# A change to a kernel

A Trainium2 kernel in Tile. Each change is traced through the code before it is run; then its result is given, and at the end why.

## The inputs

From the reference program:

~~~python
D_MODEL = 2048
BATCH = 1
SEQ = 256
DEPTH = 1
DEC_BATCH = 8
DEC_SEQ = 8
PAST_LEN = 2048
PAGE_SIZE = 128
W_A = D_MODEL // 2
HEAD_A = 64
H_A = W_A // HEAD_A
LORA_W = 64
LORA_A = 64
W_B = D_MODEL // 2
DK_B = 128
H_B = W_B // DK_B
DV_B = W_B // H_B
SHIFT_W = 3 * W_A + LORA_W + LORA_A
OFF_ZA = SHIFT_W
OFF_QB = OFF_ZA + W_A
OFF_FB = OFF_QB + W_B
OFF_IB = OFF_FB + W_B
OFF_ZB = OFF_IB + W_B
OFF_GA = OFF_ZB + W_B
OFF_GB = OFF_GA + D_MODEL
P_TOTAL = OFF_GB + D_MODEL
GLA_CHUNK = 16
NORM_EPS = 1e-6
GN_EPS = 64e-5
MAX_INPUT_GATE = 1.0 - 1e-6
kernel_name = "rwkv7_hgrn2_gated_hybrid_step"
_drawn_inputs = setup_inputs
def setup_inputs(seed: int = 0) -> dict:
    key = jax.random.key(seed)
    ks = jax.random.split(key, 24)
    f32 = jnp.float32
    def nrm(k, shape, s):
        return jax.random.normal(k, shape, f32) * s
    return {
        "x_prompt": nrm(ks[0], (BATCH, SEQ, D_MODEL), 1.0),
        "x_sample": nrm(ks[1], (DEC_BATCH, DEC_SEQ, D_MODEL), 1.0),
        "state_rwkv": nrm(ks[2], (DEPTH, DEC_BATCH, H_A, HEAD_A, HEAD_A), 0.3),
        "state_hgrn": nrm(ks[3], (DEPTH, DEC_BATCH, H_B, DK_B, DV_B), 0.3),
        "state_shift": nrm(ks[4], (DEPTH, DEC_BATCH, SHIFT_W), 1.0),
        "norm_g": 1.0 + nrm(ks[5], (DEPTH, D_MODEL), 0.05),
        "w_in": nrm(ks[6], (DEPTH, D_MODEL, P_TOTAL), D_MODEL ** -0.5),
        "shift_mu": jax.random.uniform(ks[7], (DEPTH, SHIFT_W), f32),
        "rwkv_w0": -0.5 + nrm(ks[8], (DEPTH, W_A), 0.5),
        "rwkv_w2": nrm(ks[9], (DEPTH, LORA_W, W_A), 0.5 * LORA_W ** -0.5),
        "rwkv_a0": nrm(ks[10], (DEPTH, W_A), 0.1),
        "rwkv_a2": nrm(ks[11], (DEPTH, LORA_A, W_A), 0.5 * LORA_A ** -0.5),
        "rwkv_k_k": 0.85 + nrm(ks[12], (DEPTH, W_A), 0.05),
        "rwkv_k_a": 1.0 + nrm(ks[13], (DEPTH, W_A), 0.05),
        "rwkv_r_k": nrm(ks[14], (DEPTH, H_A, HEAD_A), 0.1),
        "rwkv_ln_w": 1.0 + nrm(ks[15], (DEPTH, W_A), 0.05),
        "rwkv_ln_b": nrm(ks[16], (DEPTH, W_A), 0.01),
        "hgrn_lb_logits": nrm(ks[17], (DEPTH, W_B), 0.1),
        "hgrn_norm_g": 1.0 + nrm(ks[18], (DEPTH, DV_B), 0.05),
        "proj_a": nrm(ks[19], (DEPTH, W_A, D_MODEL), W_A ** -0.5),
        "proj_b": nrm(ks[20], (DEPTH, W_B, D_MODEL), W_B ** -0.5),
        "w_out": nrm(ks[21], (DEPTH, D_MODEL, D_MODEL), D_MODEL ** -0.5),
        "final_norm_g": 1.0 + nrm(ks[22], (D_MODEL,), 0.05),
    }
def setup_inputs(seed=0):
    import zlib
    import numpy as np
    out = dict(_drawn_inputs(seed))
    spreads = {}
    factors = {'state_hgrn': 5.254,
     'rwkv_k_k': 22.469,
     'rwkv_ln_w': 3.862,
     'rwkv_ln_b': 36.145,
     'hgrn_norm_g': 4.028}
    for name, (base, spread) in spreads.items():
        noise = np.random.default_rng([zlib.crc32(name.encode()), seed]).standard_normal(out[name].shape)
        drawn = base * np.exp(spread * noise) if base else spread * noise
        out[name] = __import__('jax').numpy.asarray(drawn.astype(out[name].dtype))
    for name, factor in factors.items():
        out[name] = (out[name] * factor).astype(out[name].dtype)
    return out
~~~

## The kernel

This version passes the check below. Parts that the changes do not touch are left out, as marked.

~~~python
import math
from contextlib import ExitStack
import concourse.bass as bass
import concourse.tile as tile
from concourse import mybir
from concourse.masks import make_identity
from concourse._compat import with_exitstack
F32 = mybir.dt.float32
F32R = mybir.dt.float32r
U8 = mybir.dt.uint8
AF = mybir.ActivationFunctionType
ALU = mybir.AluOpType
PSUM = bass.MemoryType.PSUM
D = 2048
NP_ = 256
NS = 64
NT = NP_ + NS
NSEQ = 8
LS = 8
KT = D // 128
W_A = 1024
W_B = 1024
SHIFT_W = 3200
OFF_WD = 3072
OFF_ZA = 3200
OFF_QB = OFF_ZA + W_A
OFF_FB = OFF_QB + W_B
OFF_IB = OFF_FB + W_B
OFF_ZB = OFF_IB + W_B
OFF_GA = OFF_ZB + W_B
OFF_GB = OFF_GA + D
NORM_EPS = 1e-6
GN_EPS = 64e-5
MAX_GATE = 1.0 - 1e-6
C0 = math.exp(-0.5)
EXP_LN_SET = 6
NFILL = 4
BUFS = {"r": 1, "k": 1, "v": 1, "za": 2, "q": 2, "f": 2, "i": 1, "zb": 1}
class Op:
    __slots__ = ("eng", "fn", "args", "kw", "cost", "lat", "uses", "mode", "passes", "cols", "stream",
                 "succ", "npred", "ready", "rank", "block", "margin", "wait", "port", "hold", "dma", "n", "group")
def span_of(ap):
    dims = [tuple(x) for x in ap.ap]
    step, n = dims[0]
    p0, off = divmod(ap.offset, step)
    cols = {off}
    for st, cnt in dims[1:]:
        if st:
            cols = {c + st * j for c in cols for j in range(cnt)}
    m = 0
    for c in cols:
        m |= 1 << c
    return ap.tensor.name, p0, p0 + n, m
class Recorder:
    APART, MARGIN, WAIT, OVER = 10, 250, 6000, 130
    LAT = {"PE": 215, "V": 45, "S": 45, "G": 80, "Y": 0}
    def __init__(self, engines, is_big):
        self.real, self.ops, self.spans, self.is_big = engines, [], {}, is_big
        self.block, self.wait, self.group = None, 0, None
    def proxy(self, eng):
        rec, real = self, self.real[eng]
        class Proxy:
            def __getattr__(self, name):
                return lambda *a, **k: rec.add(eng, name, getattr(real, name), a, k)
        return Proxy()
    def add(self, eng, name, fn, args, kw):
        o = Op()
        o.eng, o.fn, o.args, o.kw, o.n = eng, fn, args, kw, len(self.ops)
        aps = [x for x in (*args, *kw.values()) if hasattr(x, "start_partition")]
        out = aps[0]
        free = 1
        for d in out.shape[1:]:
            free *= d
        o.uses = []
        for j, x in enumerate(aps):
            t_ = x.tensor
            if "DRam" in type(t_).__name__:
                continue
            key = (t_.name, x.offset, tuple(map(tuple, x.ap)))
            if key not in self.spans:
                self.spans[key] = span_of(x)
            o.uses.append((*self.spans[key], j == 0, bass.MemoryType.PSUM in str(x.space)))
        o.lat = self.LAT[eng]
        o.dma = "dma" in name
        o.mode = None
        o.block, o.group = self.block, self.group
        o.margin, o.wait = 0, self.wait
        two = sum(bass.MemoryType.PSUM not in str(x.space) for x in aps[1:] if tuple(x.shape[1:]) != (1,)) > 1
        o.hold = two and eng in "VG"
        o.port = two and eng == "V" or eng == "G" and "dma" not in name
        if eng == "PE":
            lhs, rhs = aps[1], aps[2]
# ... lines 93 to 110 left out
        elif eng == "V":
# ... lines 112 to 117 left out
            if name == "tensor_tensor_scan":
                o.cost = 2 * free / 0.96 + 157
        elif eng == "S":
            o.cost = (150 if name == "copy" else 200) + free / 1.2
            if name == "copy" and not o.uses[1][5]:
                o.cost += 40
            if any(tuple(x.shape[1:]) == (1,) and free > 1 for x in aps[1:]):
                o.cost += 60
        elif eng == "G":
            o.cost = 950 if "dma" in name else 95 + free * 0.88 if name == "memset" else 200 + free * 1.66
            if "dma" in name:
                o.lat = 4500
        else:
            o.cost, o.lat = 380, 5500
        self.ops.append(o)
        return o
    def link(self):
        writers, readers, preds = {}, {}, {}
        for o in self.ops:
            o.succ, pred = [], {}
            preds[o.n] = pred
            for name, p0, p1, m, wr, psum in o.uses:
                w = writers.setdefault(name, [])
                r = readers.setdefault(name, [])
                if psum:
                    hit = lambda u: u[1] > p0 and u[0] < p1 or u[3].eng == "PE" == o.eng
                else:
                    hit = lambda u: u[1] > p0 and u[0] < p1 and u[2] & m
                for u in w:
                    if hit(u):
                        pred[u[3].n] = u[3], not u[3].eng == "PE" == o.eng
                if wr or psum:
                    for u in r:
                        if hit(u):
                            pred.setdefault(u[3].n, (u[3], psum and u[3].eng != "PE" or u[3].dma))
            for name, p0, p1, m, wr, psum in o.uses:
                if wr:
                    for book in (writers, readers):
                        book[name] = [u for u in book.get(name, []) if not (u[0] >= p0 and u[1] <= p1
                                                                          and not u[2] & ~m)]
                    writers[name].append((p0, p1, m, o))
                else:
                    readers[name].append((p0, p1, m, o))
            pred.pop(o.n, None)
        groups = {}
        for o in self.ops:
            if o.group is not None:
                groups.setdefault(o.group, []).append(o)
        for members in groups.values():
            own = {o.n for o in members}
            shared = {}
            for o in members:
                for n, (q, data) in preds[o.n].items():
                    if n not in own:
                        shared[n] = q, data or shared.get(n, (q, False))[1]
            for o in members:
                preds[o.n].update(shared)
        for o in self.ops:
            o.npred = len(preds[o.n])
            for q, data in preds[o.n].values():
                q.succ.append((o, data))
        for o in reversed(self.ops):
            o.rank = o.cost + max((q.rank + (o.lat if data else 0) for q, data in o.succ), default=0)
        for members in groups.values():
            top = max(o.rank for o in members)
            for o in members:
                o.rank = top
    def order(self):
# ... lines 186 to 196 left out
        at = {}
# ... lines 198 to 200 left out
        def choose(e):
# ... lines 202 to 211 left out
            if e == "PE":
# ... lines 213 to 218 left out
                elif own:
                    pool = own
                elif part and (run_ >= self.APART and any(t_ - o.ready >= o.wait for o in part) or len(part) == len(can)):
                    pool = part
                else:
# ... lines 224 to 229 left out
            def worth(o):
                if o.block is None:
                    return (3 if e == "Y" else 1), o.rank
                slack = (at[o.block] - gone) * 147 + max(0, free["PE"] - t_)
                return (2 if slack < 4500 else 0), -o.n
# ... lines 235 to 263 left out
def hybrid_step(ctx, tc, x_prompt, x_sample, state_rwkv, state_hgrn, state_shift, norm_g, w_in,
# ... lines 265 to 268 left out
    V, S, G, T = nc.vector, nc.scalar, nc.gpsimd, nc.tensor
    S.add_instruction(mybir.InstLoadActFuncSet(
        name=nc.get_next_instruction_name(), act_func_set_id=EXP_LN_SET, ins=[], outs=[]))
    const = ctx.enter_context(tc.tile_pool(name="const", bufs=1))
    hpool = ctx.enter_context(tc.tile_pool(name="hpool", bufs=1))
    ypool = ctx.enter_context(tc.tile_pool(name="ypool", bufs=1))
    wpool = ctx.enter_context(tc.tile_pool(name="wpool", bufs=1))
    psm = ctx.enter_context(tc.tile_pool(name="psm", bufs=2, space=PSUM))
    rec = ExitStack()
    rconst = rec.enter_context(tc.tile_pool(name="rconst", bufs=1))
    def ctile(shape, name, dt=F32, pool=rconst):
        return pool.tile(shape, dt, name=name, tag=name)
    ident = ctile([128, 128], "ident", pool=const)
# ... lines 282 to 293 left out
    hhi = hpool.tile([128, KT, NT], F32R, name="hhi", tag="hi")
    hlo = hpool.tile([128, KT, NT], F32R, name="hlo", tag="lo")
    HS = [slice(0, 64), slice(64, 128)]
    MU, W0, A0, KK_, KA, RK, LW, LB, LG, HG, NG = 0, 25, 33, 41, 49, 57, 65, 73, 81, 89, 90
    def load(w, c0, k8):
        raw = wpool.tile([128, 8, 128], F32, name="raw", tag="raw", bufs=3)
        nc.sync.dma_start(raw, w[1024 * k8:1024 * k8 + 1024, c0:c0 + 128].rearrange("(k p) c -> p k c", p=128))
        return raw
    def weights(raw, n=1, sub=V):
        hi = wpool.tile([128, 8, 128], F32R, name="whi", tag="whi", bufs=3)
        lo = wpool.tile([128, 8, 128], F32R, name="wlo", tag="wlo", bufs=3)
        for j in range(n):
            ks = slice(8 * j // n, 8 * (j + 1) // n)
            S.copy(hi[:, ks], raw[:, ks])
            sub.tensor_sub(lo[:, ks], raw[:, ks], hi[:, ks].bitcast(F32))
        return hi, lo
    def project(dst, w, c0, nk, xhi, xlo, pre=()):
        for k8 in range(nk // 8):
            hi, lo = pre[k8] if k8 < len(pre) else weights(load(w, c0, k8))
            for q in range(8):
                k = 8 * k8 + q
                T.matmul(dst, hi[:, q, :], xhi[:, k, :], start=(k == 0), stop=False)
                T.matmul(dst, hi[:, q, :], xlo[:, k, :], start=False, stop=False)
                T.matmul(dst, lo[:, q, :], xhi[:, k, :], start=False, stop=(k == nk - 1))
                yield
    def run(gen):
        for _ in gen:
            pass
    win = w_in[0]
    def main(c0, post, pre=()):
        ps = psm.tile([128, 512], F32, name="mps", tag="m")
        yield from project(ps[:, :NT], win, c0, KT, hhi, hlo, pre)
        post(ps[:, :NT])
    with tc.tile_pool(name="start", bufs=1) as st, \
            tc.tile_pool(name="pst", bufs=6, space=PSUM) as pst:
        gq = st.tile([4, 512], F32, name="gq")
        nc.sync.dma_start(gq, norm_g.rearrange("o (r c) -> (o r) c", c=512))
        gb = st.tile([128, D], F32, name="gb")
        xts = []
        for j in range(3):
            xts.append((st.tile([128, D], F32, name=f"xt{j}"), 128 if j < 2 else 64))
# ... lines 335 to 339 left out
        wraw, whi, wlo = ([wpool.tile([128, 8, 128], dt, name=n, tag=n, bufs=3) for _ in range(3)]
                          for n, dt in (("raw", F32), ("whi", F32R), ("wlo", F32R)))
        def fetch(b_, c0, k8):
            nc.sync.dma_start(wraw[b_], win[1024 * k8:1024 * k8 + 1024, c0:c0 + 128]
                              .rearrange("(k p) c -> p k c", p=128))
        def divide(b_, n, sub):
            for j in range(n):
                ks = slice(8 * j // n, 8 * (j + 1) // n)
                S.copy(whi[b_][:, ks], wraw[b_][:, ks])
                sub.tensor_sub(wlo[b_][:, ks], wraw[b_][:, ks], whi[b_][:, ks].bitcast(F32))
            return whi[b_], wlo[b_]
        for k8 in range(2):
            fetch(k8, 128 * 24, k8)
        gr = st.tile([64, 512], F32R, name="gr")
        sel = st.tile([64, 4, 128], F32R, name="sel")
# ... lines 355 to 360 left out
        rows = st.tile([128, 128], F32, name="rows")
        G.memset(rows, 0.0)
        def row_dma(r0, n, src):
            nc.sync.dma_start(rows[r0:r0 + n, :], src)
        row_dma(MU, 25, shift_mu.rearrange("o (r c) -> (o r) c", c=128))
        for r0, t_ in ((W0, w0), (A0, a0), (KK_, k_k), (KA, k_a), (LW, ln_w), (LB, ln_b), (LG, lb_logits)):
# ... lines 367 to 369 left out
        ssr = st.tile([100, 2, 128], F32, name="ssr")
        nc.sync.dma_start(ssr, state_shift[0].rearrange("s (r c) -> (s r) c", c=128)
                          .rearrange("(j q) c -> q j c", j=2))
        fetch(2, 0, 0)
        id64 = ctile([128, 64], "id64")
        G.tensor_add(id64, ident[:, 0:64], ident[:, 64:128])
        def keep_ge(ap, pattern, base, cm, fill=0.0):
            G.affine_select(out=ap, in_=ap, pattern=pattern, compare_op=ALU.is_ge, fill=fill,
                            base=base, channel_multiplier=cm)
        id32 = ctile([128, 32], "id32")
        G.tensor_add(id32, id64[:, 0:32], id64[:, 32:64])
        low_ = HS[0]
        lvs = st.tile([128, 5, 32], F32, name="lvs")
        lvz = ctile([128, 5, 2, 32], "lvz")
        seqm = ctile([128, NSEQ], "seqm")
        mk_lv = {}
        V.memset(lvs[low_], 1.0)
        G.memset(seqm[low_], 1.0)
        for n, sz in enumerate((2, 4, 8, 16, 32)):
            mk_lv[sz] = lvz[:, n]
            lv = lvs[low_, n].rearrange("p (b s) -> p b s", s=sz)
            nb = 32 // sz
            keep_ge(lv, [[-2 * sz, nb], [0, sz]], 0, 1)
            keep_ge(lv, [[2 * sz, nb], [0, sz]], sz - 1, -1)
        keep_ge(seqm[low_], [[-8, 8]], 0, 1)
        keep_ge(seqm[low_], [[8, 8]], 7, -1)
        seq4 = ctile([128, 4], "seq4")
        V.memset(lvz[low_, :, 1], 0.0)
        V.memset(lvz[HS[1], :, 0], 0.0)
        G.tensor_copy(seqm[HS[1]], seqm[low_])
        mk = ctile([128, 3, 2, 64], "mk")
        V.memset(mk[:, 0:2], 1.0)
        for c_ in range(2):
# ... lines 403 to 408 left out
        mf = st.tile([32, 3, 32], F32, name="mf")
        mu8 = ctile([128, 3, 32], "mu8", U8)
        G.memset(mf, 1.0)
        for n, sz in enumerate((8, 8, 16)):
# ... lines 413 to 423 left out
        junk = st.tile([128, D], F32, name="junk")
        ssq = [st.tile([128, 2], F32, name=f"ssq{j}") for j in range(3)]
        def squares(j, hf=None):
            xt, n = xts[j]
            cs = slice(0, D) if hf is None else slice(1024 * hf, 1024 * hf + 1024)
            S.activation(junk[:n, cs], xt[:n, cs], AF.Square, accum_out=ssq[j][:n, hf or 0:(hf or 0) + 1])
        def scale(j):
            n = xts[j][1]
            t_ = ssq[j][:n, 0:1]
            S.activation(t_, t_, AF.Ln, scale=1.0 / D, bias=eps_n[:n])
            S.activation(t_, t_, AF.Exp, scale=-0.5)
        def gain(j, k4, w=1):
            xt, n = xts[j]
            cs = slice(512 * k4, 512 * (k4 + w))
            V.scalar_tensor_tensor(xt[:n, cs], xt[:n, cs], ssq[j][:n, 0:1], gb[:n, cs], op0=ALU.mult, op1=ALU.mult)
        def span(j, k4):
            w = 4 if j < 2 else 8
            return range(w * k4, w * k4 + w), slice(w * k4, w * k4 + w), slice(128 * j, 128 * j + xts[j][1])
        def turn(j, k4):
            xt, n = xts[j]
            ps = pst.tile([128, 512], F32, name="tps", tag="t")
            tps[j, k4] = ps.rearrange("p (k t) -> p k t", t=n)
            for q, k in enumerate(span(j, k4)[0]):
                T.transpose(tps[j, k4][:, q], xt[:n, 128 * k:128 * k + 128], ident[:n, :n])
        def high(j, k4):
            _, ks, tok = span(j, k4)
            S.copy(hhi[:, ks, tok], tps[j, k4])
        def low(j, k4):
            _, ks, tok = span(j, k4)
            V.tensor_sub(hlo[:, ks, tok], tps[j, k4], hhi[:, ks, tok].bitcast(F32))
        wps = psm.tile([128, 512], F32, name="wps", tag="m")
        def warm(n):
            for _ in range(n):
                T.matmul(wps[:, :256], ones[:, :128], ones, start=True, stop=True)
        tps = {}
        with tc.manual_schedule(engines={mybir.EngineType.PE, mybir.EngineType.Activation, mybir.EngineType.DVE,
                                        mybir.EngineType.Pool}):
            ones = st.tile([128, 256], F32R, name="ones")
# ... lines 462 to 472 left out
            for c_ in range(4):
                ps = pst.tile([128, 512], F32, name="gps", tag="t")
                T.matmul(ps, sel[:, c_], gr, start=True, stop=True)
                (V.tensor_copy if c_ % 2 else S.copy)(gb[:, 512 * c_:512 * c_ + 512], ps)
            yz = ctile([128, 2, 2, 2, 64], "yz")
            yd = ctile([128, 2, 2, 64], "yd")
# ... lines 479 to 518 left out
            first_ps = psm.tile([128, 512], F32, name="mps", tag="m")
            def first(part, k4):
                w, x = ((whi, hhi), (whi, hlo), (wlo, hhi))[part]
                for k_ in range(4 * k4, 4 * k4 + 4):
                    T.matmul(first_ps[:, :NT], w[k4 // 2][:, k_ % 8], x[:, k_], start=part == 0 and k_ == 0,
                             stop=part == 2 and k_ == KT - 1)
            def half(b_, hf):
                ks = slice(4 * hf, 4 * hf + 4)
                S.copy(whi[b_][:, ks], wraw[b_][:, ks])
                G.tensor_sub(wlo[b_][:, ks], wraw[b_][:, ks], whi[b_][:, ks].bitcast(F32))
# ... lines 529 to 564 left out
            ps = pst.tile([128, 512], F32, name="cps", tag="t")
            T.transpose(ps[:, :128], rows, ident)
            V.tensor_copy(cols, ps[:, :106])
            ps = pst.tile([128, 512], F32, name="sps", tag="t")
# ... lines 569 to 583 left out
    def bounds():
        V.tensor_scalar(neg, cols[:, W0:W0 + 16], -1.0, 0.0, op0=ALU.mult, op1=ALU.add)
        V.tensor_sub(lbt[:, 0, :], cols[:, LG:LG + 8], cols[:, LG:LG + 8])
        S.activation(lbt[:, 1, :], lbt[:, 0, :], AF.Exp)
        V.reciprocal(lbt[:, 2, :], lbt[:, 1, :])
        V.tensor_mul(lbt[:, 1, :], lbt[:, 1, :], lbt[:, 2, :])
        V.tensor_sub(lbt[:, 0, :], lbt[:, 1, :], lbt[:, 1, :])
        V.tensor_scalar(omlb, lbt[:, 0, :], -1.0, 1.0, op0=ALU.mult, op1=ALU.add)
    def sigm(out, in_, bias=0.0, sign=1.0):
        S.activation(out, in_, AF.Exp, scale=-sign, bias=bias)
        S.activation(out, out, AF.Ln, bias=1.0)
        S.activation(out, out, AF.Exp, scale=-1.0)
    ya = ypool.tile([128, 8, NT], F32, name="ya", tag="ya")
    yb = ypool.tile([128, 8, NT], F32, name="yb", tag="yb")
    sga = ypool.tile([128, max(NFILL, 1), NT], F32, name="sga", tag="sga")
    pa = rec.enter_context(tc.tile_pool(name="pa", bufs=1))
    pb = rec.enter_context(tc.tile_pool(name="pb", bufs=1))
    psa = rec.enter_context(tc.tile_pool(name="psa", bufs=1, space=PSUM))
    psb = rec.enter_context(tc.tile_pool(name="psb", bufs=1, space=PSUM))
    psy = rec.enter_context(tc.tile_pool(name="psy", bufs=1, space=PSUM))
    rings = {}
    def ring(pool, tag, shape, bufs, dt, size, clear=False):
        if (pool.name, tag) not in rings:
            n_ = size or math.prod(shape[1:])
            rings[pool.name, tag] = [0, [pool.tile([128, n_], dt, name=f"{tag}_{j}", tag=f"{tag}_{j}")
                                         for j in range(bufs)]]
            for t_ in rings[pool.name, tag][1]:
                if clear:
                    G.memset(t_ if dt == F32 else t_.bitcast(F32), 0.0)
        r_ = rings[pool.name, tag]
        t_ = r_[1][r_[0] % len(r_[1])]
        r_[0] += 1
        t_ = t_[:shape[0], :math.prod(shape[1:])]
        if len(shape) == 2:
            return t_
        names = "abcdef"[:len(shape) - 1]
        return t_.rearrange(f"p ({' '.join(names)}) -> p {' '.join(names)}", **dict(zip(names, shape[1:])))
    SIZES = {"uK": 384, "uS": 384, "uE": 384, "uA": 320, "uB": 384, "uQ": 320, "big": 512, "s0t": 512, "v": 384,
             "w1": 384, "w2": 320, "w3": 320, "ks": 128, "ket": 256, "o": NT}
    CLEAR = {"uB", "uE", "ys", "rhs", "rhs2", "k3", "vm", "w1", "vt", "att", "attc", "az", "rz"}
    def at(name, shape=(128, NT), tag=None, bufs=1, dt=F32):
        tag = tag or name
        return ring(pa, tag, list(shape), bufs, dt, SIZES.get(tag), tag in CLEAR)
    def bt(name, shape=(128, NT), tag=None, bufs=1, dt=F32):
        tag = tag or name
        return ring(pb, tag, list(shape), bufs, dt, SIZES.get(tag), tag in CLEAR)
    def aps(name="aps"):
        return ring(psa, "a", [128, 512], 3, F32, None)
    def bps(name="bps"):
        return ring(psb, "b", [128, 512], 2, F32, None)
    def parts(src, tile_=at):
        hi, lo = tile_("rh", tag="rh" if tile_ is at else "vm", dt=F32R), tile_("rl", dt=F32R)
        S.copy(hi, src)
        V.tensor_sub(lo, src, hi.bitcast(F32))
        return hi, lo
    def sums(ps, mat, hi_lo):
        for j, x in enumerate(hi_lo):
            T.matmul(ps, mat, x, start=j == 0, stop=j == 1)
    def shifted(idx, dst, ps):
        p = at("pad", (128, 329))
        sm = p[:, 257:329].rearrange("p (s i) -> p s i", i=9)
# ... lines 645 to 656 left out
    def d_tail(d):
        return d[:, 256:328].rearrange("p (s i) -> p s i", i=9)[:, :, 1:9]
    def rwkv(p, r, k, vp, za):
# ... lines 660 to 672 left out
        V.tensor_scalar(kk, k, c(KK_), 0.0, op0=ALU.mult, op1=ALU.add)
# ... lines 674 to 690 left out
        S.activation(q, q, AF.Exp, scale=-0.5)
        V.tensor_mul(kk, kk, q)
        B = at("B", tag="uB")
        V.tensor_tensor_scan(B, rs_a, s, 0.0, op0=ALU.mult, op1=ALU.add)
# ... lines 695 to 706 left out
        S.activation(e2, B, AF.Exp, scale=C0)
# ... lines 708 to 732 left out
        V.tensor_scalar(a, a, 1.0, c(KA), op0=ALU.subtract, op1=ALU.mult)
        V.scalar_tensor_tensor(a, a, 1.0, k, op0=ALU.add, op1=ALU.mult)
# ... lines 735 to 737 left out
        ps = aps("ps0")
# ... lines 739 to 743 left out
        V.scalar_tensor_tensor(bon, r, c(RK), a, op0=ALU.mult, op1=ALU.mult)
        bks = at("bks", (128, 2, 2, 32))
        for a_ in range(2):
            V.tensor_mul(bks[:, a_].rearrange("p j (s i) -> p j s i", i=8),
                         bk2[:, 4, :, 32 * a_:32 * a_ + 32].rearrange("p j (s i) -> p j s i", i=8),
                         f[:, None, 8 + 4 * a_:12 + 4 * a_, None].to_broadcast([128, 2, 4, 8]))
        az = at("az", (128, 2, 2, 96))
        rz = at("rz", (128, 4, 2, 2, 8))
        for h in range(2):
            for s_ in range(2):
                own = arp[HS[h], 4, :, h]
                G.tensor_copy(az[HS[s_], h].rearrange("p a (e f) -> p a e f", f=48)[:, :, :, 8 * s_:8 * s_ + 8],
                              own[:, 0].rearrange("p (a e b i) -> p a e b i", a=2, e=2, b=2)[:, :, :, s_])
                G.tensor_copy(rz[HS[s_], :, h, s_], own[:, 1].rearrange("p (a b i) -> p a b i", b=2, i=8)[:, :, s_])
        g2 = at("g2", (128, 5, 2, 2, 64))
        M = at("M", (128, 3, 2, 64), tag="uE")
        banks = [aps("pg") for _ in HS]
        own = [ring(psy, "y", [128, 512], 1, F32, None), aps("pg")]
        side_by_side([((banks[h][:, 128 * ci:128 * ci + 128] if ci < 4 else own[h][:, :128],
                        bk2[HS[h], ci].rearrange("p j t -> p (j t)"), arp[HS[h], ci, :, h]),
                       dict(start=True, stop=True)) for ci in range(5) for h in range(2)])
        for h in range(2):
            V.tensor_mul(g2[:, 0:4, :, h].rearrange("p (a c) x t -> p a (c x) t", c=2),
                         banks[h].rearrange("p (a c t) -> p a c t", a=2, t=64),
                         mk[:, 0:2].rearrange("p c x t -> p (c x) t")[:, None].to_broadcast([128, 2, 4, 64]))
        for h in range(2):
            V.tensor_mul(g2[:, 4, :, h], own[h][:, :128].rearrange("p (x t) -> p x t", x=2), mk[:, 2])
        nd = at("nd", (128, 2, 2, 64), tag="big")
        for c_ in range(2):
            S.copy(nd[HS[c_]], g2[HS[c_], c_:4:2, 0])
        ps = aps("pM")
        for cp in range(2):
            T.transpose(ps[:, 128 * cp:128 * cp + 128], nd[:, cp].rearrange("p h t -> p (h t)"), ident)
        T.transpose(ps[:, 256:384], g2[:, 4, 0].rearrange("p h t -> p (h t)"), ident)
        xt = at("xt", (128, 6, 64), tag="uB")
        S.copy(xt[:, 0:5].rearrange("p c t -> p (c t)"), ps[:, :320])
        for h in range(2):
            for c_ in range(2):
                S.copy(M[HS[c_], 0:2, h], xt[HS[h], c_:4:2])
            S.copy(M[0:64, 2, h], xt[HS[h], 4])
        two = lambda t_, x: t_.rearrange("p a (b two) -> p a b two", two=2)[:, :, :, x]
        two4 = lambda t_, x: t_.rearrange("p a h (b two) -> p a h b two", two=2)[:, :, :, :, x]
        ys = at("ys", (128, 2, 64))
        idx = [two(id64[:, None], j).to_broadcast([128, 5, 32]) for j in range(2)]
        V.tensor_mul(two(xt[:, 0:5], 0), two(xt[:, 0:5], 0), idx[1])
        V.tensor_sub(two(xt[:, 0:5], 0), idx[0], two(xt[:, 0:5], 0))
        G.tensor_copy(two(xt[:, 0:5], 1), idx[1])
        for c_ in range(2):
            y = yz[HS[c_], :, c_]
            src = two4(g2[HS[c_], c_:4:2, 0], 1)
            ix = [two(id64[HS[c_], None], j)[:, None].to_broadcast([64, 2, 2, 32]) for j in range(2)]
            G.tensor_mul(two4(y, 1), src, ix[0])
            G.tensor_sub(two4(y, 1), ix[1], two4(y, 1))
            G.tensor_copy(two4(y, 0), ix[0])
            G.tensor_copy(yd[HS[c_]], y)
        ix = [two(id64[0:64, None], j).to_broadcast([64, 2, 32]) for j in range(2)]
        G.tensor_mul(two(ys[0:64], 1), two(g2[0:64, 4, 0], 1), ix[0])
        G.tensor_sub(two(ys[0:64], 1), ix[1], two(ys[0:64], 1))
        G.tensor_copy(two(ys[0:64], 0), ix[0])
        bk = at("bk", (128, 5, 128))
        ps = aps("pbt")
        for ci in range(4):
            T.transpose(ps[:, 128 * ci:128 * ci + 128], bk2[:, ci].rearrange("p j t -> p (j t)"), ident)
        S.copy(bk[:, 0:4].rearrange("p c k -> p (c k)"), ps)
        ps = aps("pbs")
        T.transpose(ps[:, :128], bks.rearrange("p a j t -> p (a j t)"), ident)
        S.copy(bk[:, 4], ps[:, :128])
        for sz in (2, 4, 8, 16, 32):
            smp = sz < 8
            if sz > 2:
                xt = at("xt", (128, 6, 64), tag="uB")
                px = aps("pX")
                for cp in range(2):
                    T.transpose(px[:, 128 * cp:128 * cp + 128], yd[:, cp].rearrange("p h t -> p (h t)"), ident)
                if smp:
                    T.transpose(px[:, 256:384], ys.rearrange("p h t -> p (h t)"), ident)
                n = 5 if smp else 4
                S.copy(xt[:, 0:n].rearrange("p c t -> p (c t)"), px[:, :64 * n])
            ahead = lambda t_: t_.rearrange("p (x two s) -> p x two s", two=2, s=sz)[:, :, 1, :]
            n = 5 if smp else 4
            ps = aps("pP")
            for cp in range(2):
                T.matmul(ps[:, 128 * cp:128 * cp + 128], M[:, cp].rearrange("p h t -> p (h t)"),
                         ahead(yz[:, cp].rearrange("p c h t -> p (c h t)")), start=True, stop=True)
            if smp:
                T.matmul(ps[:, 256:320], M[:, 2].rearrange("p h t -> p (h t)"), ahead(ys.rearrange("p h t -> p (h t)")),
                         start=True, stop=True)
            pp = at("pp", (128, 5, 64))
            V.tensor_mul(pp[:, :n], ps[:, :64 * n].rearrange("p (c x) -> p c x", x=64),
                         mk_lv[sz].rearrange("p h t -> p (h t)")[:, None].to_broadcast([128, n, 64]))
            ps = aps("pD")
            for cp in range(2):
                T.matmul(ps[:, 128 * cp:128 * cp + 128], xt[:, 2 * cp:2 * cp + 2, :].rearrange("p c t -> p (c t)"),
                         pp[:, 2 * cp:2 * cp + 2].rearrange("p c x -> p (c x)"), start=True, stop=True)
            if smp:
                T.matmul(ps[:, 256:320], xt[:, 4:6, :].rearrange("p c t -> p (c t)"), pp[:, 4], start=True, stop=True)
            for c_ in range(2):
                d = ps[HS[c_], :256].rearrange("p (a c x s) -> p a c x s", a=2, c=2, s=sz)[:, :, c_]
                y = yz[HS[c_], :, c_].rearrange("p a h (b two s) -> p a (h b) two s", two=2, s=sz)[:, :, :, 1, :]
                V.tensor_sub(y, y, d)
                if sz < 32:
                    S.copy(yd[HS[c_]].rearrange("p a h (b two s) -> p a (h b) two s", two=2, s=sz)[:, :, :, 1, :], y)
            if smp:
                yv = ys[0:64].rearrange("p h (b two s) -> p (h b) two s", two=2, s=sz)[:, :, 1, :]
                V.tensor_sub(yv, yv, ps[0:64, 256:320].rearrange("p (x s) -> p x s", s=sz))
        bp = parts(bon)
        pbn = aps("pbn")
        sums(pbn[:, :NT], jr_sum, bp)
# ... lines 852 to 958 left out
        py = ring(psy, "y", [128, 512], 1, F32, None)
# ... lines 960 to 978 left out
        ps = aps("pyc")
# ... lines 980 to 988 left out
        ps = aps("pvar")
        sums(ps[:, :NT], jr_mean, sp)
        S.activation(sq, ps[:, :NT], AF.Ln, bias=eps_g)
        S.activation(sq, sq, AF.Exp, scale=-0.5)
        V.tensor_mul(yc, yc, sq)
        V.tensor_scalar(yc, yc, c(LW), c(LB), op0=ALU.mult, op1=ALU.add)
        V.tensor_add(yc, yc, bon)
        V.tensor_mul(ya[:, p, :], yc, sg)
    def together(*gens):
        gens = list(gens)
        while gens:
            gens = [g for g in gens if next(g, gens) is not gens]
            if gens:
                yield
    def hgrn(hd, q, k, v, zb):
# ... lines 1004 to 1011 left out
        S.activation(lg, k, AF.Ln, scale=-1.0, bias=1.0)
        vt = bt("vt", (128, 3, 128))
        ps = bps("pvt")
# ... lines 1015 to 1025 left out
        F = bt("F")
        V.tensor_tensor_scan(F, rs_b, lg, 0.0, op0=ALU.mult, op1=ALU.add)
        F8 = F.rearrange("p (b i) -> p b i", i=8)
        R = bt("R")
# ... lines 1030 to 1038 left out
        att = bt("att", (128, 2 * 128 + 64))
# ... lines 1040 to 1067 left out
        ps = bps("pos")
# ... lines 1069 to 1085 left out
        attc = bt("attc", (128, 2, 32))
# ... lines 1087 to 1101 left out
        ps = bps("pke")
        T.transpose(ps[:, :128], es.rearrange("p x t -> p (x t)"), ident)
        k3 = bt("k3", (128, 2, 128), dt=F32R)
# ... lines 1105 to 1109 left out
        ps = bps("pot")
# ... lines 1111 to 1129 left out
        for x, e, t_, tk_ in ((kq128[:, 0], R, k, slice(0, 128)), (kq128[:, 1], F, q, slice(128, 256)),
                              (ke, R, k, slice(128, 256))):
# ... lines 1132 to 1136 left out
        ps = bps("pke2")
# ... lines 1138 to 1140 left out
        ps = bps("pse")
# ... lines 1142 to 1148 left out
        ps = bps("po")
# ... lines 1150 to 1159 left out
        ps = bps("pms")
        sums(ps[:, :NT], jr_all, sp)
        S.activation(sq, ps[:, :NT], AF.Ln, bias=eps_n)
        S.activation(sq, sq, AF.Exp, scale=-0.5)
        V.scalar_tensor_tensor(o, o, cols[:, HG:HG + 1], sq, op0=ALU.mult, op1=ALU.mult)
        V.tensor_mul(yb[:, hd, :], o, sz_)
    def shift_state():
        for g, (s_, n) in enumerate(((0, 5), (5, 4))):
            ps = bps("psh")
            T.transpose(ps[:25 * n, :128], shc[:, s_:s_ + n].rearrange("p s r -> p (s r)"), ident)
            sh = bt("sh", (125, 128), tag="ks")
            S.copy(sh[:25 * n], ps[:25 * n, :128])
            if g == 0:
                Y.dma_start(p_shift[0, 0].rearrange("(r c) -> r c", c=128), sh[:25])
            k = 1 - g
            Y.dma_start(s_shift[0, 4 * g:4 * g + 4].rearrange("s (r c) -> (s r) c", c=128), sh[25 * k:25 * k + 100])
    def side_by_side(products):
        book.group = len(book.ops)
        for args, kw in products:
            T.matmul(*args, **kw)
        book.group = None
    def wd_ad(ps):
        lsh = at("lsh", tag="uQ")
        shifted(24, lsh, ps)
        lo, hi = HS
        S.activation(lsh[lo], lsh[lo], AF.Exp, scale=2.0)
        S.activation(lsh[lo], lsh[lo], AF.Ln, bias=1.0)
        S.activation(lsh[lo], lsh[lo], AF.Exp, scale=-1.0)
        V.tensor_scalar(lsh[lo], lsh[lo], -2.0, 1.0, op0=ALU.mult, op1=ALU.add)
        for dst, low, own, other in ((lora_w, lora_lw, lo, hi), (lora_a, lora_la, hi, lo)):
            S.copy(dst[own], lsh[own])
            V.tensor_sub(low[own], lsh[own], dst[own].bitcast(F32))
            S.copy(dst[other], lsh[own])
    def record_all():
        io = {}
        ra = {"n": 0}
        mps = [psm.tile([128, 512], F32, name="mps", tag="m"), first_ps]
# ... lines 1197 to 1217 left out
        for p in range(8):
            for key, idx in (("r", p), ("k", 8 + p), ("v", 16 + p)):
                def post(ps, key=key, idx=idx):
                    t_ = at(key, (128, 384) if key == "v" else (128, NT), bufs=BUFS[key])
                    io[key] = t_
                    if key == "v":
                        G.memset(t_[:, 0:64], 0.0)
                        t_ = t_[:, 64:]
                    shifted(idx, t_, ps)
# ... lines 1227 to 1229 left out
                def post(ps, pool=pool, key=key):
                    io[key] = pool(key, (128, NT), bufs=BUFS[key])
                    S.copy(io[key], ps)
# ... lines 1233 to 1240 left out
    with tc.manual_schedule():
# ... lines 1242 to 1244 left out
        V, S, G, T, Y = (book.proxy(e) for e in ("V", "S", "G", "PE", "Y"))
        record_all()
        V, S, G, T = real
# ... lines 1248 to 1250 left out
    fin = ctx.enter_context(tc.tile_pool(name="fin", bufs=1))
    mhi = fin.tile([128, KT, NP_], F32R, name="mhi")
    mlo = fin.tile([128, KT, NP_], F32R, name="mlo")
    ms = fin.tile([128, KT, 2, NS], F32R, name="ms")
    pso = [ctx.enter_context(tc.tile_pool(name="pso0", bufs=1, space=PSUM))]
    prj = ExitStack()
    fpr = prj.enter_context(tc.tile_pool(name="fpr", bufs=1))
    psf = prj.enter_context(tc.tile_pool(name="psf", bufs=2, space=PSUM))
    def split(y, name, pool, tag):
        hi = pool.tile([128, 8, NT], F32R, name=name + "h", tag=tag)
        lo = fpr.tile([128, 8, NT], F32R, name=name + "l")
        for g in range(4):
            gs = slice(2 * g, 2 * g + 2)
            S.copy(hi[:, gs], y[:, gs])
            V.tensor_sub(lo[:, gs], y[:, gs], hi[:, gs].bitcast(F32))
        return hi, lo
    yah, yal = split(ya, "ya", fpr, "yah")
    ybh, ybl = split(yb, "yb", ypool, "ya")
    for m in range(KT):
        if m < NFILL:
            ga = sga[:, m, :]
        else:
            ga = fpr.tile([128, NT], F32, name="ga", tag="ga", bufs=2)
            run(main(OFF_GA + 128 * m, lambda ps: sigm(ga, ps)))
        gbt = fpr.tile([128, NT], F32, name="gbt", tag="gbt", bufs=2)
        run(main(OFF_GB + 128 * m, lambda ps: sigm(gbt, ps)))
        ps = psf.tile([128, 512], F32, name="ppa", tag="f")
        run(project(ps[:, :NT], proj_a[0], 128 * m, 8, yah, yal))
        mt = fpr.tile([128, NT], F32, name="mt", tag="mt", bufs=2)
        V.tensor_mul(mt, ga, ps[:, :NT])
        ps = psf.tile([128, 512], F32, name="ppb", tag="f")
# ... lines 1282 to 1289 left out
    xa = hpool.tile([128, 2, D], F32, name="xa", tag="hi")
    xb = hpool.tile([128, 2, D], F32, name="xb", tag="lo")
# ... lines 1292 to 1294 left out
    last = ctx.enter_context(tc.tile_pool(name="last", bufs=1))
    pso.append(ctx.enter_context(tc.tile_pool(name="pso1", bufs=1, space=PSUM)))
    ssq = last.tile([128, 3, 5], F32, name="ssq")
    rs = [last.tile([128, 1], F32, name=f"rs{j}") for j in range(3)]
    def fetch_columns(n, kk, pool, tag, bufs):
        raw = pool.tile([128, 2, 512], F32, name="raw", tag="raw" + tag, bufs=bufs)
        nc.sync.dma_start(raw, w_out[0, 256 * kk:256 * kk + 256, 512 * n:512 * n + 512]
                          .rearrange("(k p) c -> p k c", p=128))
        return raw
    def divide_columns(raw, pool, tag):
        hi = pool.tile([128, 2, 512], F32R, name="whi", tag="whi" + tag, bufs=1 if tag else 3)
        lo = pool.tile([128, 2, 512], F32R, name="wlo", tag="wlo" + tag, bufs=1 if tag else 3)
        S.copy(hi, raw)
        V.tensor_sub(lo, raw, hi.bitcast(F32))
        return hi, lo
    def columns(n, kk):
        return divide_columns(fetch_columns(n, kk, wpool, "", 3), wpool, "")
    def rows(pt, j, k, hi, lo):
        pt = pt[:, :hi.shape[-1]]
        first, end = k == 0, k == KT - 1
        if j < 2:
            h, l = (t_[:, k, 128 * j:128 * j + 128] for t_ in (mhi, mlo))
            T.matmul(pt, h, hi, start=first, stop=False)
            T.matmul(pt, l, hi, start=False, stop=False)
            T.matmul(pt, h, lo, start=False, stop=end)
        else:
            h = ms[:, k].rearrange("p x t -> p (x t)")
            T.matmul(pt, h, hi, start=first, stop=False)
            T.matmul(pt, h, lo, start=False, stop=end)
    def place(j, c0, w=512):
        return (slice(0, 128), slice(c0, c0 + w)) if j < 2 else (HS[c0 // 1024], slice(c0 % 1024, c0 % 1024 + w))
    def add(pt, j, n, c0, w=512):
        own, cs = place(j, c0, w)
        y = yx[j][own, cs]
        if j < 2:
            V.tensor_add(y, y, pt[:, :w])
        else:
            for sl in HS:
                V.tensor_add(y, y, pt[sl, :w])
        jk = last.tile([128, 512], F32, name="jk", tag="jk")
        S.activation(jk[own, :w], y, AF.Square, scale=D ** -0.5, accum_out=ssq[own, j, n:n + 1])
    out_tiles = lambda n: [pso[n % 2].tile([128, 512], F32, name=f"po{j}", tag=f"o{j}") for j in range(3)]
# ... lines 1337 to 1364 left out
    with tc.manual_schedule(engines={mybir.EngineType.PE, mybir.EngineType.Activation, mybir.EngineType.DVE}):
        tail.append(columns(3, 7))
        pts = out_tiles(3)
        for j in range(3):
# ... lines 1369 to 1371 left out
            for n, pt in enumerate((pts[j],) if j < 2 else (pts[j], pso[0].tile([128, 512], F32, name="po0", tag="o0"))):
# ... lines 1373 to 1398 left out
            else:
                rr = last.tile([128, 1], F32, name="rr")
# ... lines 1401 to 1410 left out
_INS = ['x_prompt', 'x_sample', 'state_rwkv', 'state_hgrn', 'state_shift', 'norm_g', 'w_in',
# ... lines 1412 to 1414 left out
_OUTS = [(1, 256, 2048), (8, 8, 2048), (1, 1, 16, 64, 64), (1, 1, 8, 128, 128), (1, 1, 3200),
         (1, 8, 16, 64, 64), (1, 8, 8, 128, 128), (1, 8, 3200)]
def kernel(**inputs):
# ... lines 1418 to 1422 left out
    for name in _INS:
        a = _np.ascontiguousarray(inputs[name])
        arrays[f"in_{name}_dram"] = a
        args.append(nc.dram_tensor(f"in_{name}_dram", a.shape, mybir.dt.from_np(a.dtype), kind="ExternalInput").ap())
    for i, shape in enumerate(_OUTS):
        args.append(nc.dram_tensor(f"out_{i}_dram", shape, F32, kind="ExternalOutput").ap())
# ... lines 1429 to 1433 left out
~~~

## The check

Each version is built for the chip and then run in the instruction-level simulator with its race detector on. The run must end, and the outputs must be finite and agree with the reference within bounds. A version can fail by a data race, a semaphore race, a deadlock, NaN or inf, wrong values, a read of memory that it has not written, or a refusal by the build. The simulator fills memory that was never written with NaN and refuses most reads of bytes that still belong to an earlier tile. Tile gives a tile its slot at its first write; tiles of one tag take their slots in the order in which the code first writes them, while other ready work may be reordered; a deadlock over slots is found when the kernel is built. The race detector takes semaphore waits and drains, with what follows from them, as order. Queue order serves between TensorE's matmuls and transposes, except in the row-tile case below; on another engine it does not order a compute instruction's write after an earlier compute instruction's read, whatever the distance. It also counts as data races, when nothing orders them, two engines on one PSUM bank and 32-partition quadrant, reads included; two matmuls from different row tiles of one tiling mode into one bank and quadrant; and two Pool instructions in which different Q7 cores both read or both write the same 16 partitions, the cores being counted from each operand's start partition. A wait on an engine's compute instruction covers its earlier compute instructions. Most reads of SBUF or PSUM bytes last written under another tensor's name are refused, padding included.

## Change 1, to the kernel above

~~~diff
--- before.py
+++ after.py
@@ -75,6 +75,8 @@
         for j, x in enumerate(aps):
             t_ = x.tensor
             if "DRam" in type(t_).__name__:
+                if t_.name.startswith("scr"):
+                    o.uses.append((t_.name, 0, 1, 1, j == 0, False))
                 continue
             key = (t_.name, x.offset, tuple(map(tuple, x.ap)))
             if key not in self.spans:
@@ -128,7 +130,7 @@
             if "dma" in name:
                 o.lat = 4500
         else:
-            o.cost, o.lat = 380, 5500
+            o.cost, o.lat = 380, 2600 if any(u[0].startswith("scr") for u in o.uses) else 5500
         self.ops.append(o)
         return o
     def link(self):
@@ -371,21 +373,24 @@
         nc.sync.dma_start(ssr, state_shift[0].rearrange("s (r c) -> (s r) c", c=128)
                           .rearrange("(j q) c -> q j c", j=2))
         fetch(2, 0, 0)
-        id64 = ctile([128, 64], "id64")
+        id64 = st.tile([128, 64], F32, name="id64")
         G.tensor_add(id64, ident[:, 0:64], ident[:, 64:128])
         def keep_ge(ap, pattern, base, cm, fill=0.0):
             G.affine_select(out=ap, in_=ap, pattern=pattern, compare_op=ALU.is_ge, fill=fill,
                             base=base, channel_multiplier=cm)
+        id8 = ctile([128, 64], "id8")
+        G.memset(id8, 0.0)
+        G.memset(id8[:, 0:64:9], 1.0)
         id32 = ctile([128, 32], "id32")
         G.tensor_add(id32, id64[:, 0:32], id64[:, 32:64])
         low_ = HS[0]
-        lvs = st.tile([128, 5, 32], F32, name="lvs")
-        lvz = ctile([128, 5, 2, 32], "lvz")
+        lvs = st.tile([128, 3, 32], F32, name="lvs")
+        lvz = ctile([128, 3, 2, 32], "lvz")
         seqm = ctile([128, NSEQ], "seqm")
         mk_lv = {}
         V.memset(lvs[low_], 1.0)
         G.memset(seqm[low_], 1.0)
-        for n, sz in enumerate((2, 4, 8, 16, 32)):
+        for n, sz in enumerate((8, 16, 32)):
             mk_lv[sz] = lvz[:, n]
             lv = lvs[low_, n].rearrange("p (b s) -> p b s", s=sz)
             nb = 32 // sz
@@ -756,7 +761,7 @@
                               own[:, 0].rearrange("p (a e b i) -> p a e b i", a=2, e=2, b=2)[:, :, :, s_])
                 G.tensor_copy(rz[HS[s_], :, h, s_], own[:, 1].rearrange("p (a b i) -> p a b i", b=2, i=8)[:, :, s_])
         g2 = at("g2", (128, 5, 2, 2, 64))
-        M = at("M", (128, 3, 2, 64), tag="uE")
+        M = at("M", (128, 2, 2, 64), tag="uE")
         banks = [aps("pg") for _ in HS]
         own = [ring(psy, "y", [128, 512], 1, F32, None), aps("pg")]
         side_by_side([((banks[h][:, 128 * ci:128 * ci + 128] if ci < 4 else own[h][:, :128],
@@ -774,32 +779,47 @@
         ps = aps("pM")
         for cp in range(2):
             T.transpose(ps[:, 128 * cp:128 * cp + 128], nd[:, cp].rearrange("p h t -> p (h t)"), ident)
-        T.transpose(ps[:, 256:384], g2[:, 4, 0].rearrange("p h t -> p (h t)"), ident)
-        xt = at("xt", (128, 6, 64), tag="uB")
-        S.copy(xt[:, 0:5].rearrange("p c t -> p (c t)"), ps[:, :320])
         for h in range(2):
             for c_ in range(2):
-                S.copy(M[HS[c_], 0:2, h], xt[HS[h], c_:4:2])
-            S.copy(M[0:64, 2, h], xt[HS[h], 4])
-        two = lambda t_, x: t_.rearrange("p a (b two) -> p a b two", two=2)[:, :, :, x]
-        two4 = lambda t_, x: t_.rearrange("p a h (b two) -> p a h b two", two=2)[:, :, :, :, x]
+                S.copy(M[HS[c_], :, h], ps[HS[h], :256].rearrange("p (a c s) -> p a c s", c=2, s=64)[:, :, c_])
+        lows = at("lows", (128, 4, 8, 8), tag="pp")
+        each = lambda n: seqm[:, None, :, None].to_broadcast([128, n, 8, 8])
+        G.tensor_mul(lows, nd.rearrange("p a h (b j) -> p (a h) b j", j=8), each(4))
+        dn = at("dn", (128, 6, 8))
+        V.tensor_reduce(dn[:, 0:4], lows.rearrange("p c b j -> p c j b"), axis=mybir.AxisListType.X, op=ALU.add)
+        V.tensor_reduce(dn[0:64, 4:6], g2[0:64, 4, 0].rearrange("p h (b j) -> p h j b", j=8),
+                        axis=mybir.AxisListType.X, op=ALU.add)
+        there = lambda t_: t_.rearrange("(c p) j -> p c j", c=6)
+        whole = lambda t_: t_.rearrange("(q i) j -> q (i j)", i=8)
+        Y.dma_start(there(scratch[0]), dn)
+        nb = at("nb", (96, 64))
+        Y.dma_start(nb, whole(scratch[0]))
+        y8 = at("y8", (96, 64))
+        V.tensor_sub(y8, id8[:96], nb)
+        t8 = at("t8", (96, 64), tag="pp")
+        four = lambda o_, *d: bass.AP(y8.tensor, y8.offset + o_, [y8.ap[0], *d])
+        t4 = t8[:, 0:4].rearrange("p (a i) -> p a i", i=2)
+        V.tensor_mul(t4, four(2, [36, 2], [8, 2]), four(19, [36, 2], [0, 2]))
+        V.tensor_add(four(3, [36, 2], [8, 2]), four(3, [36, 2], [8, 2]), t4)
+        V.tensor_mul(t4, four(10, [36, 2], [1, 2]), four(1, [36, 2], [0, 2]))
+        V.tensor_add(four(2, [36, 2], [1, 2]), four(2, [36, 2], [1, 2]), t4)
+        t64 = t8.rearrange("p (i j k) -> p i j k", j=4, k=4)
+        p16 = at("p16", (96, 4, 4))
+        V.tensor_mul(t64, four(4, [8, 4], [0, 4], [1, 4]), four(36, [0, 4], [1, 4], [8, 4]))
+        V.tensor_reduce(p16, t64, axis=mybir.AxisListType.X, op=ALU.add)
+        V.tensor_mul(t64, four(0, [8, 4], [0, 4], [1, 4]),
+                     p16.rearrange("p k j -> p j k")[:, None].to_broadcast([96, 4, 4, 4]))
+        V.tensor_reduce(four(4, [8, 4], [1, 4]), t64, axis=mybir.AxisListType.X, op=ALU.add)
+        Y.dma_start(whole(scratch[1]), y8)
+        ye = at("ye", (128, 6, 8), tag="dn")
+        Y.dma_start(ye, there(scratch[1]))
         ys = at("ys", (128, 2, 64))
-        idx = [two(id64[:, None], j).to_broadcast([128, 5, 32]) for j in range(2)]
-        V.tensor_mul(two(xt[:, 0:5], 0), two(xt[:, 0:5], 0), idx[1])
-        V.tensor_sub(two(xt[:, 0:5], 0), idx[0], two(xt[:, 0:5], 0))
-        G.tensor_copy(two(xt[:, 0:5], 1), idx[1])
+        wide = lambda t_: t_.rearrange("p h (b j) -> p h b j", j=8)
+        spread = lambda x, n: ye[x, 4 * (n == 2):4 * (n == 2) + n, None, :].to_broadcast([x.stop - x.start, n, 8, 8])
+        G.tensor_mul(yd.rearrange("p a h (b j) -> p (a h) b j", j=8), spread(slice(0, 128), 4), each(4))
+        G.tensor_mul(wide(ys[0:64]), spread(slice(0, 64), 2), each(2)[0:64])
         for c_ in range(2):
-            y = yz[HS[c_], :, c_]
-            src = two4(g2[HS[c_], c_:4:2, 0], 1)
-            ix = [two(id64[HS[c_], None], j)[:, None].to_broadcast([64, 2, 2, 32]) for j in range(2)]
-            G.tensor_mul(two4(y, 1), src, ix[0])
-            G.tensor_sub(two4(y, 1), ix[1], two4(y, 1))
-            G.tensor_copy(two4(y, 0), ix[0])
-            G.tensor_copy(yd[HS[c_]], y)
-        ix = [two(id64[0:64, None], j).to_broadcast([64, 2, 32]) for j in range(2)]
-        G.tensor_mul(two(ys[0:64], 1), two(g2[0:64, 4, 0], 1), ix[0])
-        G.tensor_sub(two(ys[0:64], 1), ix[1], two(ys[0:64], 1))
-        G.tensor_copy(two(ys[0:64], 0), ix[0])
+            S.copy(yz[HS[c_], :, c_], yd[HS[c_]])
         bk = at("bk", (128, 5, 128))
         ps = aps("pbt")
         for ci in range(4):
@@ -808,44 +828,30 @@
         ps = aps("pbs")
         T.transpose(ps[:, :128], bks.rearrange("p a j t -> p (a j t)"), ident)
         S.copy(bk[:, 4], ps[:, :128])
-        for sz in (2, 4, 8, 16, 32):
-            smp = sz < 8
-            if sz > 2:
-                xt = at("xt", (128, 6, 64), tag="uB")
-                px = aps("pX")
-                for cp in range(2):
-                    T.transpose(px[:, 128 * cp:128 * cp + 128], yd[:, cp].rearrange("p h t -> p (h t)"), ident)
-                if smp:
-                    T.transpose(px[:, 256:384], ys.rearrange("p h t -> p (h t)"), ident)
-                n = 5 if smp else 4
-                S.copy(xt[:, 0:n].rearrange("p c t -> p (c t)"), px[:, :64 * n])
+        for sz in (8, 16, 32):
+            xt = at("xt", (128, 4, 64), tag="uB")
+            px = aps("pX")
+            for cp in range(2):
+                T.transpose(px[:, 128 * cp:128 * cp + 128], yd[:, cp].rearrange("p h t -> p (h t)"), ident)
+            S.copy(xt.rearrange("p c t -> p (c t)"), px[:, :256])
             ahead = lambda t_: t_.rearrange("p (x two s) -> p x two s", two=2, s=sz)[:, :, 1, :]
-            n = 5 if smp else 4
             ps = aps("pP")
             for cp in range(2):
                 T.matmul(ps[:, 128 * cp:128 * cp + 128], M[:, cp].rearrange("p h t -> p (h t)"),
                          ahead(yz[:, cp].rearrange("p c h t -> p (c h t)")), start=True, stop=True)
-            if smp:
-                T.matmul(ps[:, 256:320], M[:, 2].rearrange("p h t -> p (h t)"), ahead(ys.rearrange("p h t -> p (h t)")),
-                         start=True, stop=True)
-            pp = at("pp", (128, 5, 64))
-            V.tensor_mul(pp[:, :n], ps[:, :64 * n].rearrange("p (c x) -> p c x", x=64),
-                         mk_lv[sz].rearrange("p h t -> p (h t)")[:, None].to_broadcast([128, n, 64]))
+            pp = at("pp", (128, 4, 64))
+            V.tensor_mul(pp, ps[:, :256].rearrange("p (c x) -> p c x", x=64),
+                         mk_lv[sz].rearrange("p h t -> p (h t)")[:, None].to_broadcast([128, 4, 64]))
             ps = aps("pD")
             for cp in range(2):
                 T.matmul(ps[:, 128 * cp:128 * cp + 128], xt[:, 2 * cp:2 * cp + 2, :].rearrange("p c t -> p (c t)"),
                          pp[:, 2 * cp:2 * cp + 2].rearrange("p c x -> p (c x)"), start=True, stop=True)
-            if smp:
-                T.matmul(ps[:, 256:320], xt[:, 4:6, :].rearrange("p c t -> p (c t)"), pp[:, 4], start=True, stop=True)
             for c_ in range(2):
                 d = ps[HS[c_], :256].rearrange("p (a c x s) -> p a c x s", a=2, c=2, s=sz)[:, :, c_]
                 y = yz[HS[c_], :, c_].rearrange("p a h (b two s) -> p a (h b) two s", two=2, s=sz)[:, :, :, 1, :]
                 V.tensor_sub(y, y, d)
                 if sz < 32:
                     S.copy(yd[HS[c_]].rearrange("p a h (b two s) -> p a (h b) two s", two=2, s=sz)[:, :, :, 1, :], y)
-            if smp:
-                yv = ys[0:64].rearrange("p h (b two s) -> p (h b) two s", two=2, s=sz)[:, :, 1, :]
-                V.tensor_sub(yv, yv, ps[0:64, 256:320].rearrange("p (x s) -> p x s", s=sz))
         bp = parts(bon)
         pbn = aps("pbn")
         sums(pbn[:, :NT], jr_sum, bp)
@@ -1163,6 +1169,8 @@
         S.activation(sq, sq, AF.Exp, scale=-0.5)
         V.scalar_tensor_tensor(o, o, cols[:, HG:HG + 1], sq, op0=ALU.mult, op1=ALU.mult)
         V.tensor_mul(yb[:, hd, :], o, sz_)
+    scr = ctx.enter_context(tc.tile_pool(name="scr", bufs=1, space=bass.MemoryType.DRAM))
+    scratch = [scr.tile([768, 8], F32, name=f"scr{j}", tag=f"scr{j}") for j in range(2)]
     def shift_state():
         for g, (s_, n) in enumerate(((0, 5), (5, 4))):
             ps = bps("psh")
~~~

### Trace

1. Hunks in order.
- `add`: a DRAM tensor named `scr*` is entered in `o.uses` as `(name, 0, 1, 1, j == 0, False)`. A Y operation that uses one gets latency 2600.
- Constants: `id64` moves to pool `st`, `id8` [128,64] is added in `rconst`, and `lvs`/`lvz` shrink from 5 to 3 levels (8, 16, 32).
- `M` becomes (128,2,2,64), tag `uE`.
- Middle of `rwkv`: the third transpose into `pM` and the first `xt` go, and `M` comes straight from PSUM. New tiles are `lows` (tag `pp`), `dn` (128,6,8), `nb`, `y8`, `t8` (tag `pp`), `p16` and `ye` (tag `dn`). There are four Y DMAs through `scratch[0]` and `scratch[1]`. `ys`, `yd` and `yz` are rebuilt from `ye`.
- Level loop: only 8, 16, 32, with the sample parts gone.
- New DRAM pool `scr`, two tiles [768,8].

2. Does the recorder keep the scratch traffic in order? The write of `scratch[0]` has j == 0, so it is a writer with span 0..1 and mask 1. The read into `nb` has the scratch at j == 1. `hit` gives `1 > 0 and 0 < 1 and 1 & 1`, so the read follows. On p = 1 the next write finds the reader in `readers` and follows it. The Trainium skill's DMA page says that two DMAs on one queue are not ordered and a completion wait is required. Tile generates that wait from the accesses in emission order. Parts of `add` are left out, but the added lines are printed. Closed.

3. Does `id64` outlive `st`? Its uses in `rwkv` (`idx`, `ix`) are all removed. Its remaining printed use is `G.tensor_add(id32, id64[:, 0:32], id64[:, 32:64])`, inside `st`. Left-out parts of `rwkv` cannot be checked for it. No printed use remains.

4. `id8`: memset 0, then `id8[:, 0:64:9]` sets elements 0, 9, ..., 63, the diagonal of an 8×8. `id8[:96]` is written before use.

5. Is `M` right? `ps` partition is (h,t) and its free index is 128·a + 64·c + s. `M[HS[c_], :, h]` takes `ps[HS[h], :256]...[:, :, c_]`, shape [64,2,64] on both sides. The old route copied the same values through `xt`. The unread third chunk is gone with the matmul that used it. Closed.

6. `lows`: `nd` seen as (128,4,8,8) times `seqm[p,b]`, where seqm is 1 for p//8 == b within a half, and `G.tensor_copy(seqm[HS[1]], seqm[low_])` fills the other half. Both inputs are SBUF, legal on Pool. Ring `pp` gets its size from its first caller: 4·8·8 = 256 elements. `pp` (4·64) and `t8` (64) fit.

7. Who writes `dn`? Its buffer is made by `at("dn", (128, 6, 8))`: `SIZES.get("dn")` is None, so n_ = 48. `CLEAR` holds "uB", "uE", "ys", ..., and not "dn", so `ring` makes no memset. Writes for p = 0:
- `V.tensor_reduce(dn[:, 0:4], ...)`: partitions 0–127, elements 0–31.
- `V.tensor_reduce(dn[0:64, 4:6], ...)`: partitions 0–63, elements 32–47.
Partitions 64–127, elements 32–47 have no writer. Then `Y.dma_start(there(scratch[0]), dn)` reads the whole 128×48.

8. Could another name with the same tag have filled them first? The only other holder is `ye = at("ye", (128, 6, 8), tag="dn")`. `Y.dma_start(ye, there(scratch[1]))` does write all 128×48, but it depends on `y8`, which depends on `nb`, which depends on the DMA of `dn`. For the first pair it is therefore later. `dn` is a new name, and a left-out line unchanged by the diff has no reason to write it. Not closed: the read is of unwritten bytes on every schedule.

9. Where would the bytes go? `there` places dn[p,c] in row 128c + p. The unwritten ones are rows 576–639 and 704–767. `whole` makes q = row // 8, so they fill partitions 72–79 and 88–95 of `nb`. `V.tensor_sub(y8, id8[:96], nb)` works on them too. They come back to ye[64:128, 4:6]. The users are `spread(slice(0, 128), 4)`, which reads ye[:, 0:4], and `spread(slice(0, 64), 2)`, which reads ye[0:64, 4:6]. So no output depends on them. That does not help, because the read itself is a fault. Pool `pa` opens after `st` closes, so the bytes are either never written (NaN) or still those of an earlier tile. Which one cannot be formed from the printed sizes.

10. The arithmetic on `y8`: entry (i,j) at 8i+j, N strictly upper.
- First trip: (0,2),(1,2) times (2,3) [offset 19] is added to (0,3),(1,3). Then (1,2),(1,3) times (0,1) is added to (0,2),(0,3). Step 36 repeats it for the lower block.
- The 4×4 step: t64[i,j,k] = y(i,4+k)·y(4+k,4+j) summed over k into `p16`. Then y(i,k)·p16[k,j] summed into (i,4+j).
This gives -A⁻¹BD⁻¹. Values are right, and the shapes are [96,4,4,4] on both operands.

11. `yd` from ye[p,c,j]·seqm[p,b], merged (a h), is right. `yz[HS[c_], :, c_]` is [64,2,2,64] from `yd[HS[c_]]`, same shape. `ys[0:64]` is written, and the rest was cleared by `CLEAR`. The sample reduction has no seqm mask, and relies on `mk[:, 2]` being block-diagonal; that mask's build is left out. Level loop: `xt` comes from `yd` at every level, and `yz` is copied back into `yd` for sz < 32. Consistent.

12. Weighing: the arithmetic, the layouts and the scratch ordering hold. One fault stands and is certain at p = 0: the DMA of `dn` to `scratch[0]` reads dn[64:128, 4:6], written by nothing. It precedes any arithmetic on those values, so NaN in `y8` would be only its consequence. The forecast is a refused read of unwritten or foreign bytes.

Verdict before the run: it reads memory that it has not written, or goes out of bounds (chance of passing: 7 in 100).

### Result

The version read memory that it had not written, or went out of bounds.

~~~text
RuntimeError: Attempt to read data for sbuf tensor dn_0_513 (id: 103) accessed memory that's potentially conflicting with
  - junk_188 (line 429, id: 46)
~~~

## Trying a fix

Steps 7 to 9 found this fault: `dn_0_513` is the `dn` buffer whose partitions 64–127, elements 32–47, nothing writes, and `junk_188` is the earlier tile from `st`. A repair must define them before the DMA; `CLEAR` does that once, when the ring is made.

~~~diff
--- before.py
+++ after.py
@@ -626,5 +626,5 @@
     SIZES = {"uK": 384, "uS": 384, "uE": 384, "uA": 320, "uB": 384, "uQ": 320, "big": 512, "s0t": 512, "v": 384,
              "w1": 384, "w2": 320, "w3": 320, "ks": 128, "ket": 256, "o": NT}
-    CLEAR = {"uB", "uE", "ys", "rhs", "rhs2", "k3", "vm", "w1", "vt", "att", "attc", "az", "rz"}
+    CLEAR = {"uB", "uE", "ys", "rhs", "rhs2", "k3", "vm", "w1", "vt", "att", "attc", "az", "rz", "dn"}
     def at(name, shape=(128, NT), tag=None, bufs=1, dt=F32):
         tag = tag or name
~~~

The memset covers all 128×48 elements and is recorded ahead of both reductions and the DMA. From p = 1 on, the gap holds bytes of `ye` in the same ring tensor; in unused blocks they alternate between identity and zero, so they stay finite. No space is added. The remaining risk is wrong values behind the refused read: the unmasked sample reduction rests on the left-out build of `mk[:, 2]`. That weighs less than the certain cure. Chance of passing: 83 in 100.

The patched version passed the check.

The run confirms that the build and simulator accept the patch and that outputs agree; a chip was not tried. It cures the fault: all of `dn` is defined before the first DMA. The change is kept whole, at the cost of one Pool memset that this first DMA now waits for. The forecast's worry about `mk[:, 2]` concerned left-out lines, and the values agree. The printed lines show no second tile to mend. Defining the bytes was not the only repair open, though the try says that a repair must: moving only the written blocks, with the scratch rows and later tiles cut to match, would also keep the unwritten bytes from being read (not run).

## Why change 1 failed

The deciding rule is the check's: most reads of bytes last written under another tensor's name are refused, this DMA's among them. Before the change, partly filled tiles such as `M` with "uE", `xt` with "uB", and `ys` stood under cleared tags. The new tag "dn" was not in `CLEAR`.

On a chip the idle rows would fill partitions 72 to 79 and 88 to 95 of `nb` and return as `ye[64:128, 4:6]`. The consumers read `ye[:, 0:4]` and `ye[0:64, 4:6]`, and the vector work on `y8` stays within each partition. By the code only the checker objects (not run).

The trace in hindsight. The forecast was right, by the real cause. Step 7 decided it by listing the writers of `dn` against the full-tile DMA, and step 8 ruled out `ye` as an earlier writer; both hold. The result settles the doubt left in step 9: the bytes belonged to an earlier tile. Steps 2, 3, 8 and 11 leaned in part on left-out lines. The patched version keeps the scratch ordering, the `id64` move and the unmasked sample reduction, so it supports steps 2, 3 and 11 in the simulator. Step 8 is borne out by the message, since the patched version clears `dn` and cannot test it. The trace named no second fault, and the run showed none.

To carry over. When a change adds a tile that is filled in parts and then read whole, by a DMA or any other instruction, list the written partitions and elements against the full range of the read, and check whether the ring clears that tag.
